# A change to a kernel

A Trainium2 kernel in raw Bass. Each change is traced through the code before it is run; then its result is given, and at the end why.

## The inputs

From the reference program:

~~~python
D_MODEL = 1024
BATCH = 1
SEQ = 256
DEPTH = 2
GRID_W = 64
CTX_LEN = 256
NORM_EPS = 1e-6
ROPE_BASE = 10000.0
NEG_INF = -1e30
A_HEADS = 8
A_KV_HEADS = 2
A_HEAD_DIM = 64
WINDOW = 128
A_BLOCK = 128
B_WIDTH = 512
B_GROUPS = 4
B_CHUNK = 128
C_HEADS = 8
C_Q_LORA = 384
C_KV_LORA = 256
C_NOPE = 64
C_ROPE = 32
C_V = 64
C_BLOCK = 128
D_WIDTH = 512
D_CONV = 3
N_EXPERTS = 16
EXPERT_FF = 1024
EC_FACTOR = 2
A_Q_W = A_HEADS * A_HEAD_DIM
A_KV_W = A_KV_HEADS * A_HEAD_DIM
EVEN_CTX_COLS = 2 * A_KV_W
EVEN_IN = EVEN_CTX_COLS + A_Q_W + 2 * B_WIDTH
EVEN_OUT = A_Q_W + B_WIDTH
ODD_CTX_COLS = C_KV_LORA + C_ROPE
ODD_IN = ODD_CTX_COLS + C_Q_LORA + 3 * D_WIDTH
ODD_OUT = C_HEADS * C_V + D_WIDTH
N_EVEN = (DEPTH + 1) // 2
N_ODD = DEPTH // 2
HEAD_DIM = 64
DIL_GROUPS = ((128, 1), (512, 4), (2048, 16))
HEADS_PER_DIL_GROUP = 4
N_HEADS_A = HEADS_PER_DIL_GROUP * len(DIL_GROUPS)
N_HEADS_B = 6
N_HEADS_C = 6
N_HEADS = N_HEADS_A + N_HEADS_B + N_HEADS_C
ROPE_THETA = 500000.0
def setup_inputs(seed=0):
    out = dict(first_inputs(seed))
    for name, value in second_inputs(seed + 1).items():
        if name != "x":
            out[name + "_2"] = value
    return out
def setup_inputs(seed=0):
    import zlib
    import numpy as np
    out = dict(_drawn_inputs(seed))
    spreads = {}
    factors = {'mod_b': 3.142,
     'norm2_g': 2.799,
     'ev_sink': 8.0,
     'ev_sgu_norm_g': 4.486,
     'od_q_norm_g': 8.0,
     'od_kv_norm_g': 8.0}
    for name, (base, spread) in spreads.items():
        noise = np.random.default_rng([zlib.crc32(name.encode()), seed]).standard_normal(out[name].shape)
        drawn = base * np.exp(spread * noise) if base else spread * noise
        out[name] = jnp.asarray(drawn.astype(out[name].dtype))
    for name, factor in factors.items():
        out[name] = (out[name] * factor).astype(out[name].dtype)
    return out
~~~

## The kernel

This version passes the check below. Parts that the changes do not touch are left out, as marked.

~~~python
from contextlib import ExitStack
import itertools
import numpy as np
import concourse.bass as bass
from concourse import mybir
F32 = mybir.dt.float32
F32R = mybir.dt.float32r
ALU = mybir.AluOpType
ACT = mybir.ActivationFunctionType
AX = mybir.AxisListType
P = 128
D = 1024
SEQ = 256
TT = SEQ // P
KD = D // P
# ... lines 16 to 18 left out
SLOTS = 6
BANKS = 8
NCOL = CHUNK // KD
GRID_W = 64
N_EXP = 16
CAP = 2 * SEQ // N_EXP
PER_GROUP = P // CAP
GROUPS = N_EXP // PER_GROUP
# ... lines 27 to 32 left out
Q_LORA, KV_LORA, KR = 384, 256, 32
# ... lines 34 to 44 left out
N_FF = 8
def steps_of(n, stages):
    last = max(lag for _, lag in stages)
# ... lines 48 to 86 left out
OD_PAIRS = OD_HEADS // 2
# ... lines 88 to 119 left out
for at in (ATT_ACT, ATT_DVE):
# ... lines 121 to 138 left out
def odz_schedule():
    before = None
# ... lines 141 to 145 left out
        before = c
    yield "tail", None, None
    yield from (("z", before, t) for t in range(z_tiles("odz", before)))
# ... lines 149 to 163 left out
    return [(name, u, e, n) for e in range(2) for n in range(len(ab_banks(AB_UNITS[u])))]
def moe_schedule():
    yield "gather", 0, None
# ... lines 167 to 172 stand in the diff
                yield "gate", g, None
            yield "body", g, e
# ... lines 175 to 181 stand in the diff
TURNS_PER_LAYER = []
ALL_BANKS, GEMM_BANKS, ATT_BANKS, LAST_BANK, MID_BANKS = range(BANKS), range(0, 4), range(4, 8), range(7, 8), range(2, 6)
def _tickets():
    turns = [0] * BANKS
    at = {ALL_BANKS: 0, GEMM_BANKS: 0, ATT_BANKS: 0, LAST_BANK: 0, MID_BANKS: 0}
    def stage(name, keys, banks=ALL_BANKS):
        for k in (range(keys) if isinstance(keys, int) else keys):
            bank = banks[at[banks] % len(banks)]
            at[banks] += 1
            BANK_OF[name, k], TURN_OF[name, k] = bank, turns[bank]
            turns[bank] += 1
    def norm(name):
        stage(name, KD)
    for layer in range(2):
        streams = 2 if layer == 0 else 1
        L = str(layer)
# ... lines 198 to 252 left out
        if layer == 0:
            stage("modrow5", 4)
        stage("selT" + L, 1)
        stage("rank" + L, 1)
        for what, g, e in moe_schedule():
            if what == "gather":
# ... lines 259 to 269 stand in the diff
    at[ALL_BANKS] = 0
    norm("nmix")
    for c in QKV_ORDER:
        stage("qkv", [(c, t) for t in range(TT)], GEMM_BANKS)
    stage("merge", [(0, "gate", k, t) for k in range(3) for t in range(TT)], GEMM_BANKS)
    for piece in range(ATT_END):
        for which, name, u in ATT_EVENTS.get(piece, ()):
            stage(which, b2_tickets(which, name, u), ATT_BANKS)
    at[ALL_BANKS] = 4
    stage("merge", [(0, "branch", k, t) for k in range(3) for t in range(TT)])
    stage("merge", [(1, what, k, t) for what in ("gate", "branch") for k in range(3) for t in range(TT)])
# ... lines 281 to 284 left out
        stage(which, [(j, m) for m in range(4)] if which == "up" else [(j, t, h) for t in range(TT) for h in range(2)])
    TURNS_PER_LAYER[:] = [now - then for now, then in zip(turns, before)]
# ... lines 287 to 300 left out
def _chunks():
# ... lines 302 to 310 left out
    for n, key in enumerate(mods):
# ... lines 312 to 319 left out
    in_ring = [("moe0", k) for k in range(6 * N_EXP)] + [("odz", c) for c in ODZ_ORDER] + [("ukv", 0)]
    for key in in_ring + [("mix1", c) for c in range(2)] + [("moe1", k) for k in range(6 * N_EXP)]:
        put(key, None if key in EXTRA else next(ring.get(key[0], ring["odd"])))
    first = len(SLOT_OF)
    lap = [("qkv", c) for c in QKV_ORDER] + [("merge", c) for c in range(8)] + [("wo", c) for c in range(3)] + FF_ORDER
    assert len(lap) % SLOTS == len(lap) % len(B2_SLOTS) == 0
    CHUNK_LAP["b2"] = len(lap) // SLOTS
    for layer in range(B2_LAYERS):
        for n, key in enumerate(lap):
# ... lines 329 to 332 left out
B2_FIRST, N_CHUNKS = _chunks()
LOADS_OF = [SLOT_OF[:n + 1].count(s) for n, s in enumerate(SLOT_OF)]
QUARTERS = 4
LOADED_BY_QUARTERS, FREED_BY_QUARTERS = set(), set()
# ... lines 337 to 343 stand in the diff
def loads_of(n):
    return LOADS_OF[n]
def freed_for(n, quarter):
    before = [m for m in range(n) if SLOT_OF[m] == SLOT_OF[n]]
    if not before:
        return 0
    lent = (SLOT_OF[n] in SPARE_SLOTS) * ((n >= CHUNK_AT["moe0", 0]) + (n >= CHUNK_AT["moe1", 0]))
    still = QUARTERS - 1 - quarter if n in LOADED_BY_QUARTERS and before[-1] in FREED_BY_QUARTERS else 0
    return FREES_OF[before[-1]] + lent - still
def b2_chunk(name, k, layer):
    return CHUNK_AT[name, k] + layer * (CHUNK_LAP["b2"] * SLOTS)
# ... lines 355 to 373 left out
PIECES_PER_CHUNK = CHUNK // PIECE
# ... lines 375 to 378 left out
def fills_last(name, k, m):
    last = m == PIECES_PER_CHUNK - 1
# ... lines 381 to 394 left out
    before = None
# ... lines 396 to 408 left out
        before = (name, k)
# ... lines 410 to 415 left out
def _axial(rot):
    rows = SEQ // GRID_W
    row = np.repeat(np.arange(rows, dtype=np.float32), GRID_W)
# ... lines 419 to 424 left out
    return _rope(8, (np.arange(SEQ, dtype=np.float32)[:, None] * inv.astype(np.float32)[None, :]).astype(np.float32))
# ... lines 426 to 464 left out
EV_WEIGHTS = ((19456, 19968), (20480, 20992))
OD_WEIGHTS = ((7040, 19456), (6528, 22016))
SPARE_XN, SPARE_ZB, SPARE_CONV, SPARE_Q, SPARE_ODW, SPARE_JUNK, SPARE_RTMP = 0, 0, 3072, 3584, 5120, 6144, 6656
# ... lines 468 to 473 stand in the diff
B2_QT, B2_KT, B2_Q, B2_K = 0, 3072, 6144, 7168
B2_MASK, B2_ROPE, B2_RTMP = 19968, 21760, 21792
B2_BS, B2_BPT = 8192, 19456
# ... lines 477 to 482 left out
def program(nc, stream, base_c, small_c, ccols, x_in, modb, ev_pack, od_rope, od_pack, b2_masks, b2_rope, gains, out):
    with ExitStack() as ctx:
# ... lines 485 to 487 left out
        def sem(name):
            if name not in sems:
                sems[name] = ctx.enter_context(nc.semaphore(name))
            return sems[name]
        ring = sb("ring", [P, SLOTS, CHUNK])
# ... lines 493 to 503 left out
        slot_loaded = [sem(f"slot_loaded{s}") for s in range(SLOTS)]
        slot_free = [sem(f"slot_free{s}") for s in range(SLOTS)]
        filled_sem = [sem(f"filled{b}") for b in range(BANKS)]
        drained_sem = [sem(f"drained{b}") for b in range(BANKS)]
        def region(off, *shape):
            n = int(np.prod(shape))
            v = arena[:, off:off + n]
            if len(shape) == 2:
                return v.rearrange("p (a b) -> p a b", a=shape[0])
            if len(shape) == 3:
                return v.rearrange("p (a b c) -> p a b c", a=shape[0], b=shape[1])
            return v
        def parts(name, off, *shape):
# ... lines 517 to 524 left out
        def bank(name, key):
            return psum[BANK_OF[name, key]]
        def chunk(name, k):
            return ring[:, slot_of(CHUNK_AT[name, k]), :]
        def piece_of(name, k, m):
# ... lines 530 to 532 left out
            else:
                kts = 1 if name == "down" else 2
# ... lines 535 to 537 left out
        class Banks:
            def __init__(self, eng):
                self.eng, self.layer = eng, 0
            def turn(self, ticket, back=0):
                return TURN_OF[ticket] + (self.layer - back) * TURNS_PER_LAYER[BANK_OF[ticket]]
            def filled(self, name, key):
                self.eng.wait_ge(filled_sem[BANK_OF[name, key]], self.turn((name, key)) + 1)
            def drained(self, name, key, back=0):
                self.eng.wait_ge(drained_sem[BANK_OF[name, key]], self.turn((name, key), back) + 1)
            def vacant(self, name, key):
                if self.turn((name, key)):
                    self.eng.wait_ge(drained_sem[BANK_OF[name, key]], self.turn((name, key)))
        def frees(name, key):
            return drained_sem[BANK_OF[name, key]]
        def fills(name, key):
# ... lines 553 to 559 stand in the diff
            def add(self, ins):
                ins.then_inc(self.sem, 1)
                self.n += 1
            def sync(self):
                self.eng.wait_ge(self.sem, self.base + self.n)
# ... lines 565 to 570 left out
        bc = region(BC, 2, D)
        xn4 = region(XN, 4, D)
# ... lines 573 to 598 left out
        od_cat = region(OD_CAT, TT, D)
        moe_ht = [region(MOE_HT, KD, 512), region(MOE_HT, KD, SEQ)]
        moe_xn = region(MOE_XN, 4, D)
# ... lines 602 to 606 left out
        moe_gtst = region(MOE_GTST, 512)
        moe_xst = region(MOE_XST, 2 * KD * P)
        def moe_x(streams):
            n = KD * PER_GROUP * streams * CAP
            return moe_xst[:, 0:n].rearrange("p (k e s c) -> p k e s c", k=KD, e=PER_GROUP, s=streams)
        moe_sil = region(MOE_G, 2, 256)
# ... lines 613 to 618 stand in the diff
            v = spare_ring[:, off:off + int(np.prod(shape))]
            if len(shape) == 1:
                return v
# ... lines 622 to 626 left out
        od_xn = spare(SPARE_XN, 4, D)
# ... lines 628 to 691 left out
        def z_piece(name, c, k):
            w, rows = z_width(name, c), (k + OD_PAIRS) % KD if name == "mix1" else k
# ... lines 694 to 709 left out
        def _(sp):
# ... lines 711 to 728 left out
            rows = out.rearrange("a (t p) d -> p (a t) d", p=P)
            sp.wait_ge(sem("result0"), 1)
            sp.dma_start(rows[:, 0, :], b2_result[:, 0, :]).then_inc(sem("stored"), 16)
            sp.wait_ge(sem("result1"), 2)
            sp.dma_start(rows[:, 1, :], b2_result[:, 1, :]).then_inc(sem("stored"), 16)
            sp.wait_ge(sem("stored"), 32)
        @block.gpsimd
        def _(pool):
# ... lines 737 to 752 left out
            Banks(pool).drained("sgu", 3)
# ... lines 754 to 756 left out
            Banks(pool).drained("logit0", 0)
# ... lines 758 to 771 left out
            Banks(pool).drained("logit1", 0)
# ... lines 773 to 782 left out
        def _(pe):
# ... lines 784 to 786 left out
            def mm(o, lhsT, rhs, start, stop, sig=None):
                ins = pe.matmul(o, lhsT, rhs, start=start, stop=stop)
                if sig is not None:
                    ins.then_inc(sig, 1)
                elif owed:
                    ins.then_inc(slot_free[owed.pop(0)], 1)
# ... lines 793 to 818 left out
            def z_product(name, c, k):
# ... lines 820 to 835 left out
                for t in range(tiles):
                    width = z_width(name, c) if t < TT or name != "odz" else KV_LORA + KR
# ... lines 838 to 890 left out
            def mod_row(name, n, src, s):
                b.vacant(name, n)
                for qq in range(2):
                    at = 32 * (2 * (n % 2) + qq) + s
                    mm(bank(name, n)[:, qq * 256:(qq + 1) * 256], ident[:, at:at + 1].to_broadcast([P, P]), src, True, True,
                       fills(name, n) if qq == 1 else None)
# ... lines 897 to 900 left out
            def experts(layer):
                L = str(layer)
                streams = 2 - layer
                tiles = TT * streams
                rows = streams * CAP
                parts = P // rows
# ... lines 907 to 936 left out
                mm(o[:, 0:ne], tri_le, mkT[:, 0:ne], True, True)
                mm(o[:, ne:2 * ne], ones, mkT[:, 0:ne], True, False)
                mm(o[:, ne:2 * ne], tri_le, mkT[:, ne:2 * ne], False, True, fills("rank" + L, 0))
                width, yw = NCOL // parts, D // parts
                def gather(g):
                    pe.wait_ge(sem("hot" + L), (g + 1) * tiles)
                    for k in range(KD):
                        b.vacant("gather" + L, (g, k))
                        for s in range(streams):
                            for t in range(TT):
                                tok = s * TT + t
                                mm(bank("gather" + L, (g, k))[:, s * P:(s + 1) * P], moe_xn[:, tok, k * P:(k + 1) * P], moe_oh[:, tok, :],
                                   t == 0, t == TT - 1,
                                   fills("gather" + L, (g, k)) if (s, t) == (streams - 1, TT - 1) else None)
                def gate_turns(g):
                    pe.wait_ge(sem("gated" + L), (g + 1) * tiles)
                    b.vacant(moe, (g, "gate"))
                    for t in range(tiles):
                        turn(bank(moe, (g, "gate"))[:, t * P:(t + 1) * P], moe_gw[:, t, :],
# ... lines 956 to 970 stand in the diff
                        pe.wait_ge(sem(f"quarter{quarter}_of{n}"), 16)
                    elif quarter == 0 and (moe, at) in EXTRA:
                        x = EXTRA.index((moe, at))
# ... lines 974 to 979 left out
                def hidden(g, e, key, c):
                    at = (g * PER_GROUP + e) * 6 + c
                    xs = moe_x(streams)[:, :, e].rearrange("p k s c -> p k (s c)")
                    o = bank(moe, (g, e, key))
                    for k in range(KD):
# ... lines 985 to 990 left out
                        for q in range(parts):
                            last = k == KD - 1 and q == parts - 1
# ... lines 993 to 996 left out
                def turn_hidden(g, e, c):
                    b.drained(moe, (g, e, f"b{c}"))
                    b.vacant(moe, (g, e, f"t{c}"))
                    for j in range(width // P):
                        turn(bank(moe, (g, e, f"t{c}"))[:, j * P:(j + 1) * P], moe_g[:, c, j * P:(j + 1) * P],
                             sig=fills(moe, (g, e, f"t{c}")) if j == width // P - 1 else None)
                def down(g, e, c, kts):
                    at = (g * PER_GROUP + e) * 6 + 4 + c
                    o = bank(moe, (g, e, "y"))
                    for kt in kts:
# ... lines 1007 to 1010 left out
                        q, j = kt // (width // P), kt % (width // P)
                        lhs = moe_gtr[:, e % 2, c, j * P + q * rows:j * P + (q + 1) * rows]
                        for n in range(parts):
                            last = c == 1 and kt == 3 and n == parts - 1
                            mm(o[n * rows:(n + 1) * rows, 0:yw], lhs, moe_rows(moe, at, kt, 4)[:, n * yw:(n + 1) * yw],
                               c == 0 and kt == 0, c == 1 and kt == 3, fills(moe, (g, e, "y")) if last else None)
                        quarter_done(at, kt)
                for what, g, e in moe_schedule():
# ... lines 1019 to 1029 stand in the diff
                        hidden(g, e, "a0", 0)
                        hidden(g, e, "b0", 1)
                        hidden(g, e, "a1", 2)
                    elif what == "body":
                        turn_hidden(g, e, 0)
                        hidden(g, e, "b1", 3)
                    else:
                        down(g, e, 0, (0, 1))
                        turn_hidden(g, e, 1)
                        down(g, e, 0, (2, 3))
                        b.drained(moe, (g, e, "t1"))
                        down(g, e, 1, (0, 1, 2, 3))
# ... lines 1042 to 1079 left out
            def ev_out(u):
# ... lines 1081 to 1086 left out
                for n, kt in enumerate(ev_keys(u)):
                    for e in range(2):
                        cols = slice(64 * e, 64 * e + 64)
                        last = kt == 3
# ... lines 1091 to 1236 left out
            def od_out(u):
# ... lines 1238 to 1243 left out
                for n in range(4):
                    for e in range(2):
                        cols = slice(64 * e, 64 * e + 64)
                        mm(bank("odatt", ("o", u))[cols, 0:P], od_v[:, n, (2 * j + e) * 64:(2 * j + e + 1) * 64], od_pt[u % 2][:, e, n, :],
# ... lines 1248 to 1257 left out
            for i in range(B2_LAYERS):
                b.layer = i
                def x_turns(name, ks, ready):
                    for k in ks:
                        b.vacant(name, k)
                        for t in range(TT):
# ... lines 1264 to 1270 stand in the diff
                    x_turns("nmlp", ks, lambda k, t: b.drained("wo", (k // 3, t)))
                def split_piece(name, k, m, products):
                    p = PIECE_AT[name, k, m]
                    pe.wait_ge(sem("w_lo"), i * len(PIECES) + p + 1)
                    _, wh, wl = piece_of(name, k, m)
                    for n, (xh, xl, kt, cols, o, start, stop, ticket) in enumerate(products):
                        passes = [(xh, wh[:, kt, cols]), (xh, wl[:, kt, cols]), (xl, wh[:, kt, cols])]
                        for q, (x, w) in enumerate(passes):
# ... lines 1279 to 1283 left out
                            mm(o, x, w, start and q == 0, stop and q == 2, sig)
                    if m == PIECES_PER_CHUNK - 1:
                        used(name, k)
                def by_tokens(name, k, m, xh, xl, key, span, width):
                    out = []
                    for kt in (2 * m, 2 * m + 1):
                        for t in range(TT):
                            first, last = span(kt)
# ... lines 1292 to 1307 left out
                def columns_ready(pairs):
                    for pair in sorted(pairs):
                        for wh in range(2):
                            b.drained("qkT", (wh, pair // 4, pair % 4 // 2))
                def softmax_pair(kind, u):
# ... lines 1313 to 1315 left out
                    if kind == "s":
# ... lines 1317 to 1319 left out
                        for n, (first, end) in enumerate(ab_banks(unit)):
                            at = first
                            while at < end:
                                pair, t, kt = blocks[at]
# ... lines 1324 to 1340 left out
                    else:
# ... lines 1342 to 1347 left out
                        for r, (first, end) in enumerate(ab_rows(unit)):
                            key = (kind, u, r)
                            for m in range(first, end):
                                pair, _, kt = blocks[m]
# ... lines 1352 to 1355 left out
                def stick_pair(kind, j):
                    pair = 9 + j
# ... lines 1358 to 1388 left out
                for c in QKV_ORDER:
                    for t in range(TT):
                        b.vacant("qkv", (c, t))
                    for m in range(PIECES_PER_CHUNK):
                        if c == QKV_ORDER[0]:
                            for k in (2 * m, 2 * m + 1):
                                b.drained("nmix", k)
# ... lines 1396 to 1447 left out
                def down_ff(j):
# ... lines 1449 to 1452 left out
                    for m in range(PIECES_PER_CHUNK):
                        last = m == PIECES_PER_CHUNK - 1
# ... lines 1455 to 1458 left out
                def down_last(j):
# ... lines 1460 to 1467 left out
                    for n, (t, m, h) in enumerate(order):
                        if m not in [before[1] for before in order[:n]]:
                            pe.wait_ge(sem("w_lo"), i * len(PIECES) + PIECE_AT["down", j, m] + 1)
                        _, wh, wl = piece_of("down", j, m)
                        k, rows, cols = j % 2 * 4 + m, slice(t * P, (t + 1) * P), slice(h * 512, (h + 1) * 512)
# ... lines 1473 to 1485 left out
        def _(act):
            b = Banks(act)
            squares = [0]
            def copy(o, i, sig=None):
                ins = act.activation(o, i, ACT.Copy)
                if sig is not None:
                    ins.then_inc(sig, 1)
            def root(v, width, sig):
                act.activation(v, v, ACT.Sqrt, bias=eps, scale=1.0 / width).then_inc(sig, 1)
# ... lines 1495 to 1498 left out
            def square_sums(x, junk, tiles, ready, which=None):
# ... lines 1500 to 1502 left out
                for t in which or range(tiles):
# ... lines 1504 to 1507 left out
                    root(ss[:, t:t + 1], D, sem("root"))
# ... lines 1509 to 1516 left out
            def norm_split(half, pieces):
# ... lines 1518 to 1527 left out
                def high(k):
                    b.drained("n1_0", k)
                    copy(z_hi[:, k, :], z_tokens[:, k % 4, :], sem("z_tok_hi"))
# ... lines 1531 to 1538 left out
            def stream_split(name, s, tok, halves=range(2)):
                cols = slice(s * SEQ, (s + 1) * SEQ)
                for half in halves:
# ... lines 1542 to 1549 left out
                    for k in range(4 * half, 4 * half + 4):
                        b.drained(name, k // 2)
                        copy(z_hi[:, k, cols], z_tokens[:, k % 4, cols], sem("z_tok_hi"))
# ... lines 1553 to 1555 left out
            def z_split(name, c, k):
# ... lines 1557 to 1568 left out
                copy(high, src, sem("z_w_hi"))
            def mod_row(name, n):
                b.filled(name, n)
                dst = bc[:, n // 2, :].rearrange("p (c q j) -> p q c j", c=2, q=4)[:, 2 * (n % 2):2 * (n % 2) + 2]
                copy(dst, bank(name, n)[:, :].rearrange("p (q c j) -> p q c j", q=2, c=2), frees(name, n))
            def experts(layer):
                L = str(layer)
                moe = "moe" + L
                streams = 2 - layer
                tiles = TT * streams
                rows = streams * CAP
                parts = P // rows
                width = NCOL // parts
                b.drained("logitT" + L, 0)
                act.activation(lge[:, 0:tiles * N_EXP], lg[:, 0:tiles * N_EXP], ACT.Exp).then_inc(sem("lgt_exp"), 1)
                if layer == 0:
# ... lines 1585 to 1593 stand in the diff
                            b.filled(moe, (g, e, f"a{c}"))
                            act.activation(moe_sil[:, c, 0:width], bank(moe, (g, e, f"a{c}"))[:, 0:width], ACT.Silu)\
                                .then_inc(frees(moe, (g, e, f"a{c}")), 1)
                    elif what == "down":
                        for c in range(2):
                            b.filled(moe, (g, e, f"t{c}"))
                            copy(moe_gtr[:, e % 2, c, 0:width], bank(moe, (g, e, f"t{c}"))[:, 0:width], frees(moe, (g, e, f"t{c}")))
# ... lines 1601 to 1605 left out
            def ev_z_out(c):
                for t in range(4 if c < 2 else TT):
                    b.filled("evz", (c, t))
                    dst = (ev_u[:, t, :], ev_v[:, t, :], ev_vkq[:, t, 0:512], ev_vkq[:, t, 512:768])[c]
                    act.activation(dst, bank("evz", (c, t))[:, 0:z_width("evz", c)],
                                   ACT.Gelu_apprx_tanh if c < 2 else ACT.Copy).then_inc(frees("evz", (c, t)), 1)
# ... lines 1612 to 1629 left out
            def after_slot(p):
# ... lines 1631 to 1647 left out
                if p in CAT_HEADS:
# ... lines 1649 to 1651 left out
                    copy(z_hi[:, k, :], ev_ot[:, k, :], sem("cat_hi"))
                for k in CAT_TURNS.get(p, ()):
                    b.filled("cat0", k)
                    copy(z_hi[:, k, :], bank("cat0", k)[:, :], sem("cat_hi"))
                if p in GATE_ROWS:
                    act.wait_ge(sem("cat_lo"), EV_PAIRS)
                    mod_row("modrow0", GATE_ROWS[p])
# ... lines 1659 to 1662 left out
                    z_split(*Z_PIECES[p + EARLY_SPLIT])
                after_slot(p)
            square_sums(X, region(MIX_JUNK, 1, D), 4, lambda t: act.wait_ge(sem("x_mix"), 4 + t + 1))
# ... lines 1666 to 1674 stand in the diff
            n_sq = [0]
            def lora_squares(parts):
                for src, col in parts:
# ... lines 1678 to 1726 left out
            copy(od_kt[0][64:OD_DIM, :, :], bank("odkrT", 0)[64:OD_DIM, :].unsqueeze(1).to_broadcast([KR, 4, 512]), sem("od_kr_copied"))
# ... lines 1728 to 1734 left out
            for k in range(KD - OD_PAIRS):
                b.filled("cat1", k)
                copy(c1_hi[:, k, :], bank("cat1", k)[:, 0:SEQ], sem("cat_hi"))
            for kind, u, step in od_steps(OD_LAGS_ACT):
# ... lines 1739 to 1754 left out
                else:
                    b.filled("odatt", ("o", u))
                    copy(c1_hi[:, KD - OD_PAIRS + j, t * P:(t + 1) * P], bank("odatt", ("o", u))[:, 0:P], sem("od_out_hi"))
# ... lines 1758 to 1767 left out
            for i in range(B2_LAYERS):
# ... lines 1769 to 1774 left out
                def roots(at):
                    act.wait_ge(sem("b2_sq"), n_squares[0])
                    root(ss[:, at:at + TT], D, sem("b2_root"))
                def x_ready(t):
                    if i == 0:
                        x_done(act, 1, t)
                    else:
                        for h in range(2):
                            b.drained("down", (N_FF - 1, t, h), 1)
                def split_weights(name, k, m):
# ... lines 1785 to 1795 left out
                    copy(high, src, sem("w_hi"))
# ... lines 1797 to 1802 left out
                def attention(kind, name, u):
# ... lines 1804 to 1841 left out
                    else:
# ... lines 1843 to 1846 left out
                        copy(o_hi[:, half, :], b2_ocat[:, half, :], sem("ocat_hi"))
# ... lines 1848 to 1858 left out
                for what, name, k, m in split_order(ATT_CHUNKS + MLP_CHUNKS):
                    if what == "piece":
                        split_weights(name, k, m)
                        if (name, k, m) == ("qkv", QKV_ORDER[0], 3):
                            token_squares(X, region(B2_JUNK1, TT, D), 0, x_ready)
                            if i == 0:
                                act.wait_ge(sem("b2_xg"), TT)
                                token_squares(region(B2_XG, TT, D), region(B2_JUNK1, TT, D), TT, lambda t: act.wait_ge(sem("b2_sq"), t + 1))
                            roots(0)
                        elif (name, k, m) == ("qkv", QKV_ORDER[1], 1) and i == 0:
                            act.wait_ge(sem("b2_sums"), 1)
                            root(ss[:, TT:2 * TT], D, sem("b2_root"))
# ... lines 1871 to 1889 left out
                    elif what == "out" and name == "up":
                        for n in range(PIECES_PER_CHUNK):
# ... lines 1892 to 1894 left out
                            copy(b2_part[:, n, :], bank("up", (k, n))[:, SEQ:2 * SEQ], sem("b2_part"))
                    elif what == "late" and name == "up":
                        for n in range(2):
                            act.wait_ge(sem("b2_squared"), i * (2 * N_FF) + 2 * k + n + 1)
                            at = k % 2 * 4 + 2 * n
                            copy(o_hi[:, at:at + 2, :], b2_sq[:, n, :].rearrange("p (m q) -> p m q", m=2), sem("hidden_hi"))
# ... lines 1901 to 1905 left out
                    elif what == "late" and (name, k) == ("wo", 2):
                        token_squares(X, region(B2_JUNK2, TT, D), 0, lambda t: [b.drained("wo", (c, t)) for c in range(3)])
                        roots(0)
            junk, last = region(B2_JUNK2, TT, D), N_FF - 1
            n = squares[0]
            warm_up(warm[0])
            for h in range(2):
                b.drained("down", (last, 0, h))
            act.activation(junk[:, 0, :], X[:, 0, :], ACT.Square, accum_out=ss[:, 0:1]).then_inc(sem("sq"), 1)
            act.wait_ge(sem("sq"), n + 1)
            root(ss[:, 0:1], D, sem("root"))
            b.drained("down", (last, 1, 0))
            act.activation(junk[:, 1, 0:512], X[:, 1, 0:512], ACT.Square, accum_out=ss[:, 1:2]).then_inc(sem("sq"), 1)
            act.wait_ge(sem("sq"), n + 2)
            act.activation(ss[:, 1:2], ss[:, 1:2], ACT.Identity, bias=eps, scale=1.0 / D).then_inc(sem("sq"), 1)
            act.wait_ge(sem("gained"), 1)
            act.wait_ge(sem("last_rstd"), 1)
            act.activation(b2_result[:, 0, :], b2_result[:, 0, :], ACT.Copy, scale=rstd[:, 0:1]).then_inc(sem("result0"), 1)
            b.drained("down", (last, 1, 1))
            act.activation(junk[:, 1, 512:D], X[:, 1, 512:D], ACT.Square, accum_out=ss[:, 2:3]).then_inc(sem("sq"), 1)
            act.wait_ge(sem("sq"), n + 4)
            act.activation(ss[:, 2:3], ss[:, 2:3], ACT.Sqrt, bias=ss[:, 1:2], scale=1.0 / D).then_inc(sem("root"), 1)
            act.wait_ge(sem("gained"), 2)
            act.wait_ge(sem("last_rstd"), 2)
            act.activation(b2_result[:, 1, 0:512], b2_result[:, 1, 0:512], ACT.Copy, scale=rstd[:, 1:2]).then_inc(sem("result1"), 1)
        @block.vector
        def _(dve):
# ... lines 1933 to 2008 left out
            def add_gated(name, key, gate, x, tmp, width, sig=None):
                b.filled(name, key)
                dve.tensor_tensor(tmp[:, 0:width], bank(name, key)[:, 0:width], gate, ALU.mult).then_inc(frees(name, key), 1)
# ... lines 2012 to 2017 left out
            def mix_add(name, c, t):
                cols = slice(c * 512, (c + 1) * 512)
                tmp = mix_tmp[name == "mix1"]
                add_gated(name, (c, t), bc[:, t // TT, cols], X[:, t, cols], tmp[:, t % 2], 512, sem("x_mix"))
            def cat_low(layer, k, whole, width, sig):
                high, low = (c1_hi, c1_lo) if layer else (z_hi, z_lo)
                dve.wait_ge(sem("cat_hi"), KD * layer + k + 1)
                dve.tensor_tensor(low[:, k, 0:width], whole, high[:, k, 0:width].bitcast(F32), ALU.subtract).then_inc(sig, 1)
# ... lines 2026 to 2034 left out
            def combine_add(layer, g, n):
                name, t, c = f"comb{layer}", n // 2, n % 2
                x = X[:, t, c * 512:(c + 1) * 512]
                b.filled(name, (g, n))
                if g:
                    b.drained(name, (g - 1, n))
                dve.tensor_tensor(x, x, bank(name, (g, n))[:, :], ALU.add).then_inc(frees(name, (g, n)), 1)
            def experts(layer):
                L = str(layer)
                moe = "moe" + L
                streams = 2 - layer
                tiles = TT * streams
                rows = streams * CAP
                parts = P // rows
                width = NCOL // parts
# ... lines 2050 to 2080 left out
                yw = D // parts
                by_expert = lambda v: v.rearrange("p (e c) -> p e c", e=PER_GROUP)
                slots = iota.unsqueeze(1).to_broadcast([P, PER_GROUP, CAP])
                def one_hot(g):
                    for weigh in (False, True):
                        if weigh and g:
                            b.filled(moe, (g - 1, "gate"))
                        for tok in range(tiles):
# ... lines 2089 to 2094 left out
                            else:
                                dve.tensor_tensor(hot, spread(pos), slots, ALU.is_equal).then_inc(sem("hot" + L), 1)
                def gathered(g):
                    for k in range(KD):
                        b.filled("gather" + L, (g, k))
                        for s in range(streams):
                            ks = k * streams + s
                            ins = dve.tensor_scalar(moe_x(streams)[:, k, :, s, :], by_expert(bank("gather" + L, (g, k))[:, s * P:(s + 1) * P]),
                                                    scale[:, ks:ks + 1], shift[:, ks:ks + 1], ALU.mult, ALU.add)
                        ins.then_inc(frees("gather" + L, (g, k)), 1)
                def product(g, e, c):
                    b.filled(moe, (g, e, f"b{c}"))
                    b.drained(moe, (g, e, f"a{c}"))
                    dve.tensor_tensor(moe_g[:, c, 0:width], moe_sil[:, c, 0:width], bank(moe, (g, e, f"b{c}"))[:, 0:width], ALU.mult)\
                        .then_inc(frees(moe, (g, e, f"b{c}")), 1)
                def gated_out(g, e):
                    b.filled(moe, (g, e, "y"))
                    rows_of = slice(e * CAP, (e + 1) * CAP)
                    for s in range(streams):
                        for n in range(parts):
                            at, cols = n * rows + s * CAP, slice(n * yw, (n + 1) * yw)
# ... lines 2116 to 2121 stand in the diff
                one_hot(0)
# ... lines 2123 to 2138 stand in the diff
                            one_hot(g + 1)
                for t in range(TT):
                    x_done(dve, layer, t)
            scaled(X, xn4, 4, 4)
# ... lines 2143 to 2152 left out
            def ev_divide(u):
                cols, n = slice(2 * u, 2 * u + 2), len(ev_keys(u)) * P
# ... lines 2155 to 2300 left out
                    dve.wait_ge(sem("conv_done"), t + 1)
            for what, c, k in odz_schedule():
                if what == "w":
                    if not early_split("odz", c, k):
# ... lines 2305 to 2311 stand in the diff
                        stream_split("n1c", 1, 16, [CTX_SPLITS[k]])
                    if c == 3 and k in LORA_SCALES:
                        if k == LORA_SCALES[0]:
                            dve.wait_ge(sem("lora_root"), 2)
# ... lines 2316 to 2387 left out
            for i in range(B2_LAYERS):
# ... lines 2389 to 2396 left out
                def down_add(k, t, h):
                    b.filled("down", (k, t, h))
                    if k:
                        b.drained("down", (k - 1, t, h))
                    x = X[:, t, h * 512:(h + 1) * 512]
                    dve.scalar_tensor_tensor(out=x, in0=bank("down", (k, t, h))[:, :], scalar=mlp_scale[:, t:t + 1], in1=x,
                                             op0=ALU.mult, op1=ALU.add).then_inc(frees("down", (k, t, h)), 1)
                def final_gain():
                    dve.wait_ge(sem("fg_in"), 16)
                    for t in range(TT):
                        dve.tensor_tensor(region(B2_XG, TT, D)[:, t, :], X[:, t, :], final_g[0], ALU.mult).then_inc(sem("b2_xg"), 1)
# ... lines 2408 to 2515 left out
                def branch(c, n):
                    for t in range(TT):
                        gate, key = (c, "gate", n, t), (c, "branch", n, t)
                        b.filled("merge", key)
                        b.drained("merge", gate)
# ... lines 2521 to 2586 left out
            last, gain_row = N_FF - 1, final_g[1]
# ... lines 2588 to 2590 left out
            for h in range(2):
                b.drained("down", (last, 0, h))
# ... lines 2593 to 2596 left out
            b.drained("down", (last, 1, 0))
# ... lines 2598 to 2602 left out
            b.drained("down", (last, 1, 1))
# ... lines 2604 to 2608 left out
def _lay_out(a):
# ... lines 2610 to 2616 left out
    def columns(name, w, width=NCOL, first=0):
# ... lines 2618 to 2626 left out
    for layer in range(2):
        columns(f"mod{layer}", a["mod_w"][layer])
        at = CHUNK_AT[f"moe{layer}", 0]
# ... lines 2630 to 2642 left out
    per = CHUNK_LAP["b2"] * SLOTS
# ... lines 2644 to 2653 left out
        at = 0
# ... lines 2655 to 2662 left out
    rows = lambda v: np.broadcast_to(v.reshape(1, -1), (P, v.size))
# ... lines 2664 to 2692 left out
~~~

## The check

Each version is built for the chip and then run in the instruction-level simulator with its race detector on. The run must end, and the outputs must be finite and agree with the reference within bounds. A version can fail by a data race, a semaphore race, a deadlock, NaN or inf, wrong values, a read of memory that it has not written, or a refusal by the build. The simulator fills memory that was never written with NaN and refuses most reads of bytes that still belong to an earlier tile.

## Change 1, to the kernel above

~~~diff
--- before.py
+++ after.py
@@ -167,6 +167,8 @@
     for g in range(GROUPS):
         for e in range(PER_GROUP):
             yield "head", g, e
+            if (g, e) == (GROUPS - 1, PER_GROUP - 1):
+                yield "comb", g, None
             if e == 0:
                 if g:
                     yield "comb", g - 1, None
@@ -175,7 +177,7 @@
             if e == PER_GROUP - 1 and g < GROUPS - 1:
                 yield "gather", g + 1, None
             yield "down", g, e
-    yield "comb", GROUPS - 1, None
+    yield "last", GROUPS, None
 FF_ORDER = pipeline(N_FF, [("up", 0), ("down", 1)])
 BANK_OF = {}
 TURN_OF = {}
@@ -259,11 +261,12 @@
                 stage("gather" + L, [(g, k) for k in range(KD)])
             elif what == "gate":
                 stage("moe" + L, [(g, "gate")])
-            elif what == "comb":
-                if layer == 0 and g == GROUPS - 1:
-                    stage("modrow1", 4, ATT_BANKS)
+            elif what in ("comb", "last"):
+                if layer == 0 and what == "last":
                     at[ALL_BANKS] = 0
                 stage("comb" + L, [(g, m) for m in range(2 * TT * streams)])
+                if layer == 0 and what == "comb" and g == GROUPS - 1:
+                    stage("modrow1", 4)
             else:
                 stage("moe" + L, [(g, e, k) for k in (("a0", "b0", "a1") if what == "head" else ("t0", "b1") if what == "body" else ("y", "t1"))])
     before = list(turns)
@@ -337,7 +340,7 @@
 for L in range(2):
     in_order = [CHUNK_AT[f"moe{L}", k] for k in range(6 * N_EXP) if (f"moe{L}", k) not in EXTRA]
     FREED_BY_QUARTERS.update(in_order[:2])
-    LOADED_BY_QUARTERS.update(in_order[SLOTS:SLOTS + 2] + in_order[-1:])
+    LOADED_BY_QUARTERS.update(in_order[SLOTS:SLOTS + 2] + in_order[-2:])
 FREES_OF = [sum(QUARTERS if m in FREED_BY_QUARTERS else 1 for m in range(n + 1) if SLOT_OF[m] == s) for n, s in enumerate(SLOT_OF)]
 def slot_of(n):
     return SLOT_OF[n]
@@ -468,6 +471,7 @@
 MOE_XN, MOE_HT, MOE_YST, MOE_OH, MOE_AFF = 0, 4096, 4096, 8192, 22528
 MOE_GW, MOE_XST, MOE_G, MOE_GTR, MOE_GTST = 8704, 17408, 19456, 20480, 21504
 MOE_W = 22016
+MOE_LAST = (6144, 6400, 6912)
 MIX_TMP, MIX_JUNK = 7168, 8192
 OD_KT, OD_ZA, OD_ZC, OD_CQT, OD_CKVT, OD_KRS, OD_ROPE = (2048, 7808), 4096, 5440, 6016, 6784, 9856, 10880
 OD_QT, OD_S, OD_PT, OD_SHIFT, OD_CONVW, OD_RTMP, OD_CAT = 15360, 4096, (9856, 21504), 19968, 20480, 4096, 13312
@@ -553,7 +557,7 @@
             return filled_sem[BANK_OF[name, key]]
         def x_done(eng, layer, t):
             for c in range(2):
-                Banks(eng).drained(f"comb{layer}", (GROUPS - 1, 2 * t + c))
+                Banks(eng).drained(f"comb{layer}", (GROUPS, 2 * t + c))
         class Steps:
             def __init__(self, eng, semaphore):
                 self.eng, self.sem, self.base, self.n = eng, semaphore, 0, 0
@@ -613,6 +617,7 @@
         moe_g = region(MOE_G + 512, 2, 256)
         moe_gtr = region(MOE_GTR, 2, 2, 256)
         moe_yst = region(MOE_YST, 2, D)
+        last_gates, last_y, last_scale = (region(at, width) for at, width in zip(MOE_LAST, (SEQ, 512, 512)))
         mix_tmp = [region(at, 2, 512) for at in (MIX_TMP, MIX1_TMP)]
         spare_ring = ring[:, len(B2_SLOTS):SLOTS, :].rearrange("p a b -> p (a b)")
         def spare(off, *shape):
@@ -956,15 +961,35 @@
                              sig=fills(moe, (g, "gate")) if t == tiles - 1 else None)
                 def combine(g):
                     b.drained(moe, (g, "gate"))
+                    n_in = PER_GROUP - (g == GROUPS - 1)
+                    slots = slice(0, n_in * CAP)
                     for n in range(2 * tiles):
                         t, c = n // 2, n % 2
                         if n == 0 and streams == 2:
-                            pe.wait_ge(sem("gated_x"), (g + 1) * PER_GROUP)
+                            pe.wait_ge(sem("gated_x"), g * PER_GROUP + n_in)
                         elif n == (2 * TT if streams == 2 else 0):
-                            b.drained(moe, (g, PER_GROUP - 1, "y"))
+                            b.drained(moe, (g, n_in - 1, "y"))
                         b.vacant("comb" + L, (g, n))
-                        mm(bank("comb" + L, (g, n))[:, :], moe_gtst[:, t * P:(t + 1) * P],
-                           moe_yst[:, t // TT, c * 512:(c + 1) * 512], True, True, fills("comb" + L, (g, n)))
+                        mm(bank("comb" + L, (g, n))[:, :], moe_gtst[slots, t * P:(t + 1) * P],
+                           moe_yst[slots, t // TT, c * 512:(c + 1) * 512], True, True, fills("comb" + L, (g, n)))
+                def last_combine(g):
+                    b.drained(moe, (GROUPS - 1, "gate"))
+                    b.drained(moe, (GROUPS - 1, PER_GROUP - 1, "y"))
+                    name = "comb" + L
+                    for n in range(2 * tiles):
+                        b.vacant(name, (g, n))
+                    in_bank = 512 // yw
+                    for pair in range(0, 2 * tiles, 4):
+                        for turn_of in range(in_bank):
+                            if turn_of:
+                                pe.wait_ge(sem("last_half"), 4)
+                            for n in range(pair, pair + 4):
+                                t, c = n // 2, n % 2
+                                h = (turn_of + t) % in_bank
+                                first = (c * in_bank + h) * rows + (t // TT) * CAP
+                                r = slice(first, first + CAP)
+                                mm(bank(name, (g, n))[:, h * yw:(h + 1) * yw], last_gates[r, t % TT * P:(t % TT + 1) * P], last_y[r, 0:yw],
+                                   True, True, fills(name, (g, n)) if turn_of == in_bank - 1 else sem("last_half"))
                 def quarter_in(at, quarter):
                     n = CHUNK_AT[moe, at]
                     if quarter and n in LOADED_BY_QUARTERS:
@@ -1019,11 +1044,13 @@
                     if what == "gather":
                         gather(g)
                     elif what == "comb":
+                        combine(g)
                         if layer == 0 and g == GROUPS - 1:
                             for n in range(4):
                                 v = 2 + 3 * (n // 2)
                                 mod_row("modrow1", n, mrow[:, 2 * v * P:(2 * v + 2) * P], 0)
-                        combine(g)
+                    elif what == "last":
+                        last_combine(g)
                     elif what == "gate":
                         gate_turns(g)
                     elif what == "head":
@@ -1264,7 +1291,7 @@
                             ready(k, t)
                             turn(bank(name, k)[:, t * P:(t + 1) * P], X[:, t, k * P:(k + 1) * P], sig=fills(name, k) if t == TT - 1 else None)
                 if i == 0:
-                    x_turns("nmix", range(KD), lambda k, t: b.drained("comb1", (GROUPS - 1, 2 * t + k // 4)))
+                    x_turns("nmix", range(KD), lambda k, t: b.drained("comb1", (GROUPS, 2 * t + k // 4)))
                 else:
                     x_turns("nmix", range(KD), lambda k, t: b.drained("down", (N_FF - 1, t, k // 4), 1))
                 def nmlp_turns(ks):
@@ -1585,9 +1612,26 @@
                     act.wait_ge(sem("x_mix"), 8)
                     for n in range(4):
                         mod_row("modrow5", n)
+                def last_rows(g):
+                    if layer:
+                        b.drained("modrow1", 3)
+                    else:
+                        b.drained("modrow5", 3)
+                    yw = D // parts
+                    for q in range(4):
+                        r, s, n = slice(q * CAP, (q + 1) * CAP), q % streams, q // streams
+                        copy(last_gates[r, :], bank(moe, (g, "gate"))[P - CAP:P, s * SEQ:(s + 1) * SEQ])
+                        act.activation(last_scale[r, 0:yw], bc[r, s if streams == 2 else 1, n * yw:(n + 1) * yw], ACT.Copy)\
+                            .then_inc(sem("last_scale"), 1)
                 for what, g, e in moe_schedule():
+                    if what == "comb" and (layer, g) == (0, GROUPS - 1):
+                        b.drained(moe, (g, PER_GROUP - 2, "y"))
+                        for n in range(4):
+                            mod_row("modrow1", n)
                     if what == "gate":
                         b.filled(moe, (g, "gate"))
+                        if g == GROUPS - 1:
+                            last_rows(g)
                         copy(moe_gtst[:, 0:tiles * P], bank(moe, (g, "gate"))[:, 0:tiles * P], frees(moe, (g, "gate")))
                     elif what == "head":
                         for c in range(2):
@@ -1666,9 +1710,6 @@
             b.drained("modcol0", 1)
             norm_out("n2_0", moe_ht[0], 4, A2[0], B2[0])
             experts(0)
-            b.drained("moe0", (GROUPS - 1, PER_GROUP - 1, "y"))
-            for n in range(4):
-                mod_row("modrow1", n)
             square_sums(X, od_xn, 4, lambda t: x_done(act, 0, t), range(TT))
             b.drained("modcol1", 0)
             stream_split("n1x", 0, 8)
@@ -2116,6 +2157,11 @@
                             ins = dve.tensor_tensor(moe_yst[rows_of, s, cols], bank(moe, (g, e, "y"))[at:at + CAP, 0:yw],
                                                     bc[rows_of, s if streams == 2 else 1, cols], ALU.mult)
                         ins.then_inc(sem("gated_x") if s < streams - 1 else frees(moe, (g, e, "y")), 1)
+                def last_out():
+                    key = (GROUPS - 1, PER_GROUP - 1, "y")
+                    b.filled(moe, key)
+                    dve.wait_ge(sem("last_scale"), 4 * layer + 4)
+                    dve.tensor_tensor(last_y[:, 0:yw], bank(moe, key)[:, 0:yw], last_scale[:, 0:yw], ALU.mult).then_inc(frees(moe, key), 1)
                 def combined(g):
                     for n in range(2 * tiles):
                         combine_add(layer, g, n)
@@ -2123,16 +2169,18 @@
                 for what, g, e in moe_schedule():
                     if what == "gather":
                         gathered(g)
-                    elif what == "comb" and (layer, g) == (0, GROUPS - 1):
+                    elif what == "last" and layer == 0:
                         for n in range(2 * TT):
                             combine_add(layer, g, n)
                         scaled(X, od_xn, 4, 12, range(TT))
-                    elif what == "comb":
+                    elif what in ("comb", "last"):
                         combined(g)
                     elif what == "head":
                         product(g, e, 0)
                     elif what == "body":
                         product(g, e, 1)
+                    elif what == "down" and (g, e) == (GROUPS - 1, PER_GROUP - 1):
+                        last_out()
                     elif what == "down":
                         gated_out(g, e)
                         if e == 1 and g < GROUPS - 1:
@@ -2305,7 +2353,7 @@
                         z_split("odz", c, k)
                     if c == 1:
                         for n in CTX_ADDS.get(k, ()):
-                            combine_add(0, GROUPS - 1, n)
+                            combine_add(0, GROUPS, n)
                         if k in CTX_SCALES:
                             scaled(X, od_xn, 4, 12, [CTX_SCALES[k]])
                     if c == 2 and k in CTX_SPLITS:
~~~

### Trace

1. Hunks in order.
- `moe_schedule`: `comb` 3 moves to just after `head` (3,3); the tail becomes `("last", 4)`.
- `_tickets`: banks for `comb` 3, `modrow1` (now from ALL_BANKS) and `last`.
- `LOADED_BY_QUARTERS`: `in_order[-2:]`.
- `MOE_LAST` at 6144, 6400 and 6912: `last_gates` (256), `last_y` (512), `last_scale` (512).
- `x_done`, `nmix`, `CTX_ADDS`: key 3 becomes 4.
- PE: `combine` takes 96 rows for g = 3; `last_combine` is new; `modrow1` follows `combine(3)`.
- ACT: `last_rows` is new, `modrow1` moves inside the loop, and a wait on y(3,3) is removed.
- DVE: `last_out` replaces `gated_out` for (3,3); the `last` branch is new.

2. Numbers. CAP = 32, PER_GROUP = GROUPS = 4. Layer 0: streams 2, rows 64, parts 2, yw 512, in_bank 1, tiles 4. Layer 1: streams 1, rows 32, parts 4, yw 256, in_bank 2, tiles 2.

3. Does PE run in ticket order? With a0 of (3,3) on bank p, the ring gives b0 p+1, a1 p+2, comb 3 p+3..p+10, modrow1 p+11..p+14, t0 and b1 p+15 and p+16, then y and t1 (mod 8). PE issues head, `combine(3)`, `mod_row`, body and down: the same order. In layer 0 `at[ALL_BANKS] = 0` precedes the last eight, so they start at bank 0, as `comb` 3 did. ATT_BANKS loses four tickets, and 4 mod 4 is 0. Layer 1 resets to 0 before `nmix`, and `before = list(turns)` follows both layers. The tickets agree.

4. Can the moved `comb` 3 deadlock? Comb n = 5, 6, 7 fall on the banks of a0, b0, a1. ACT frees a0 and a1 in `head`, DVE frees b0 in `product(3,3,0)`, and both precede `comb` on their queues. PE waits `gated_x` for g*4 + n_in = 12 + 3 = 15. `gated_out` increments once per expert in layer 0, and fifteen experts precede. For g < 3 the value is still (g+1)*4. Then y(3,2) is drained. DVE adds all eight banks, since `combined(3)` now runs in layer 0 too. Modrow1 lands on the banks of comb n = 0..3, freed by those adds. ACT waits y(3,2) and then the modrow fills, neither of which needs later ACT work. No cycle appears.

5. Does the early `modrow1` overwrite `bc` under a reader? It writes both rows of `bc` while expert (3,3) is still to be scaled. `last_out` reads `last_scale` instead, copied by `last_rows` at gate 3, before ACT's wait on y(3,2). The final `gated_out` reader is (3,2), covered by `b.drained(moe, (g, PER_GROUP - 2, "y"))`. Inside `last_rows`, reading `bc` after ACT's own writes is covered by `drained("modrow5", 3)` or `drained("modrow1", 3)`. Closed.

6. Do the rows match? `down` writes y rows n*rows + s*32. Layer 0, q = 0..3: s = q%2, n = q//2, row 32q = n*64 + s*32. Layer 1: s = 0, n = q, row 32q. The four copies cover all 128 partitions of `last_scale`, and DVE waits 4*layer + 4, which is 4 and then 8. Gate rows P-CAP:P are expert 3's slots, consistent with `rows_of` for e = 3. Source partition 96 and targets 0/32/64/96 are quadrant starts. ACT reads PSUM and writes SBUF, which is legal.

7. `last_combine`, layer 0: n = 0 reads rows 0–31; n = 1 rows 64–95; n = 4 (t = 2, stream 1) rows 32–63, gate columns 0–127; n = 7 rows 96–127, columns 128–255. Each fills one whole bank. Layer 1, turn 0: n = 0 takes h 0, row 0; n = 1 row 64; n = 2 takes h 1, row 32; n = 3 row 96. Turn 1 swaps h. Every output half is written once, with x columns c*512 + h*256, matching part c*2 + h.

8. Can two row tiles meet in one bank? The PSUM page of the Trainium skill says different row tiles may not access one bank at once. In layer 1 each bank receives two row tiles, but turn 1 waits `last_half` at 4, and turn 0 makes exactly four increments on completion. Layer 0 uses one matmul per bank, and all eight `vacant` waits come first. A second `start=True` clears bits, not the first half's data. Closed.

9. Who orders the new operands? `last_gates` copies carry no increment, but the following `moe_gtst` copy increments the gate's drain semaphore on the strict FIFO ACT queue, and PE waits on it. `last_y` is ordered by y(3,3) drained. `moe_gtst[0:96]` and `moe_yst[0:96]` drop the rows of expert 3, so the unwritten last quarter is not used for group 3.

10. Is 6144–7424 free? `moe_yst` ends at 4096 + 2048 = 6144. `moe_ht[0]` spans 4096–8192 but already shares with `moe_yst`, so it is dead by then; `moe_ht[1]` ends at 6144. `MIX_TMP` at 7168 belongs to mix0, earlier. OD_CQT, OD_CKVT and B2_Q, B2_K overlap later: their values derive from products that PE issues after `last_combine`, so a write behind a filled wait comes after those reads. The arena writes of `sp` and `pool` are left out and cannot be checked.

11. Removed y(3,3) wait on ACT: the following `square_sums` waits `x_done`, now comb (4, n), which follows `last_out`. Context adds use key 4, and `combine_add` with g = 4 waits comb (3, n), all drained. Any left-out line naming comb (GROUPS - 1) would be weaker; none is printed.

12. Slot frees. `mm` pops `owed` only on unsignalled matmuls. `last_combine` signals all of its own, and modrow1 no longer follows the last down. The first following product uses a chunk whose slot was freed by an earlier chunk, so no cycle is visible; the slot map is left out. `in_order[-2:]` makes the first `down` chunk quarter-loaded; `quarter_in` tests the same set, and `freed_for` subtracts only when the previous chunk is in FREED_BY_QUARTERS. New semaphores: six quarters plus two; the total is not printed.

13. Weighing. The riskiest new access is the two-row-tile write into one bank in layer 1, closed by `pe.wait_ge(sem("last_half"), 4)`. Next is the early overwrite of `bc`, closed by the y(3,2) wait and the `last_scale` copy. Remaining doubt lies in left-out arena writers and the semaphore total. The forecast is a pass.

Verdict before the run: it passes the check (chance of passing: 77 in 100).

### Result

The version passed the check. It also gave the right result on a Trainium2 chip.

## Why change 1 passed

A near version failed with a data race:

~~~text
PsumBankConflict: PSUM bank conflict (core 0): PE WRITE(bank7) and the earlier PE WRITE(bank7) both use PSUM bank 7, partitions 0-31, and nothing orders them: the earlier instruction is PE instruction #6663 and engine PE is only synchronized with PE instructions through #6662. PSUM collision: two Tensor Engine matmuls from different row tiles (stationary operands at SBUF partitions 0 and 32, tiling mode 32x128) write the same PSUM bank quadrant (partitions 0-127 and 0-127) without ordering. The PE array runs different row tiles of one tiling mode concurrently; on trn2 this is NRT error 1004 (PSUM_COLLISION) at 4 or more fp32 columns per matmul and silently wrong sums at 1-2 columns.
[cut]
~~~

From that version to this one:

~~~diff
--- before.py
+++ after.py
@@ -982,4 +982,6 @@
                     for pair in range(0, 2 * tiles, 4):
                         for turn_of in range(in_bank):
+                            if turn_of:
+                                pe.wait_ge(sem("last_half"), 4)
                             for n in range(pair, pair + 4):
                                 t, c = n // 2, n % 2
@@ -988,5 +990,5 @@
                                 r = slice(first, first + CAP)
                                 mm(bank(name, (g, n))[:, h * yw:(h + 1) * yw], last_gates[r, t % TT * P:(t % TT + 1) * P], last_y[r, 0:yw],
-                                   True, True, fills(name, (g, n)) if turn_of == in_bank - 1 else None)
+                                   True, True, fills(name, (g, n)) if turn_of == in_bank - 1 else sem("last_half"))
                 def quarter_in(at, quarter):
                     n = CHUNK_AT[moe, at]
~~~

The change could most easily have broken in layer 1's `last_combine`. There `in_bank = 512 // yw` is 2, so each of the four banks is filled by two matmuls whose operands start at different partitions: for n = 0, row 0 in turn 0 and row 32 in turn 1. Those are different row tiles. The rule comes from both the PSUM skill page and the message: different row tiles of one tiling mode may not write one bank quadrant at once, and queue order on TensorE does not separate them.

What keeps it right is `pe.wait_ge(sem("last_half"), 4)` before turn 1, together with `sem("last_half")` as the completion signal of each turn-0 matmul. Turn 0 makes exactly four increments, so the wait passes only when all four first halves are done. In layer 0 `in_bank` is 1, each bank gets one matmul, and the semaphore stays at 0.

The near version lacks exactly these two things: no wait, and `None` as the signal. Its message names two PE writes to bank 7, with "stationary operands at SBUF partitions 0 and 32, tiling mode 32x128", and PE synchronized only through #6662 when #6663 is the earlier write. That fits n = 0 (rows 0, then 32).

The trace in hindsight. Step 8 decided it: two row tiles per bank in layer 1, four increments, a wait at 4. Recounting rows gives 0, 64, 32, 96 in turn 0 and 32, 96, 0, 64 in turn 1, as step 7 says.

Step 12 is right at "`last_combine` signals all of its own, and modrow1 no longer follows the last down": the first half is true, but the old `modrow1` has unsignalled matmuls only for `qq` 0, and the old `combine` signalled all of its own too. That second half is true as well.

Steps 10 and 12 rested on left-out lines: the `sp` and `pool` arena writers, the slot map and the semaphore total. The pass settles these for the simulator and the build; the separate chip run gave the right result.

To carry over. When a change takes matmul operands from 32-row slices at different partitions and writes parts of one PSUM bank quadrant from them in one tiling mode, check that a completion wait or an explicit drain separates matmuls whose operands start at different row tiles, and count the increments a wait needs.
